# A change to a kernel

A Trainium2 kernel in Tile for eight cores. Each change is traced through the code before it is run; then its result is given, and at the end why.

## The inputs

From the reference program:

~~~python
D_MODEL = 1024
BATCH = 1
SEQ = 256
DEPTH = 1
EPS = 1e-5
NEG_INF = -1e30
A_HEADS = 8
A_HEAD_DIM = 64
A_WIDTH = A_HEADS * A_HEAD_DIM
A_PATTERNS = ((128, 1), (512, 4), (2048, 16))
A_QBLOCK = 64
B_HEADS = 8
B_NOPE = 64
B_ROPE = 32
B_V = 64
B_WIDTH = B_HEADS * B_V
Q_LORA = 256
KV_LORA = 128
ROPE_THETA = 10000.0
B_QBLOCK = 128
OFF_QA = 0
OFF_KA = OFF_QA + A_WIDTH
OFF_VA = OFF_KA + A_WIDTH
OFF_CQ = OFF_VA + A_WIDTH
OFF_CKV = OFF_CQ + Q_LORA
OFF_KR = OFF_CKV + KV_LORA
OFF_GA = OFF_KR + B_ROPE
OFF_GB = OFF_GA + D_MODEL
IN_COLS = OFF_GB + D_MODEL
N_EXPERTS = 32
TOP_K = 4
D_EXPERT = D_MODEL
SWIGLU_LIMIT = 7.0
SWIGLU_ALPHA = 1.702
MOE_BLOCK = 256
kernel_name = "hybrid_dilated_mla_moe_encoder"
_drawn_inputs = setup_float32
def setup_float32(seed: int = 0) -> dict:
    key = jax.random.key(0)
    ks = jax.random.split(key, 20)
    n = jax.random.normal
    f = jnp.float32
    return {
        "x": n(ks[0], (BATCH, SEQ, D_MODEL), f),
        "norm1_g": 1.0 + 0.02 * n(ks[1], (DEPTH, D_MODEL), f),
        "w_in": n(ks[2], (DEPTH, D_MODEL, IN_COLS), f) * D_MODEL ** -0.5,
        "q_a_norm_g": 1.0 + 0.02 * n(ks[3], (DEPTH, Q_LORA), f),
        "kv_a_norm_g": 1.0 + 0.02 * n(ks[4], (DEPTH, KV_LORA), f),
        "w_uq": n(ks[5], (DEPTH, Q_LORA, B_HEADS, B_NOPE + B_ROPE), f) * Q_LORA ** -0.5,
        "w_uk": n(ks[6], (DEPTH, KV_LORA, B_HEADS, B_NOPE), f) * KV_LORA ** -0.5,
        "w_uv": n(ks[7], (DEPTH, KV_LORA, B_HEADS, B_V), f) * KV_LORA ** -0.5,
        "w_a_out": n(ks[8], (DEPTH, A_WIDTH, D_MODEL), f) * A_WIDTH ** -0.5,
        "w_b_out": n(ks[9], (DEPTH, B_WIDTH, D_MODEL), f) * B_WIDTH ** -0.5,
        "w_o": n(ks[10], (DEPTH, D_MODEL, D_MODEL), f) * D_MODEL ** -0.5,
        "norm2_g": 1.0 + 0.02 * n(ks[11], (DEPTH, D_MODEL), f),
        "w_router": n(ks[12], (DEPTH, D_MODEL, N_EXPERTS), f) * D_MODEL ** -0.5,
        "b_router": 0.01 * n(ks[13], (DEPTH, N_EXPERTS), f),
        "w_gate_up": n(ks[14], (DEPTH, N_EXPERTS, D_MODEL, 2 * D_EXPERT), f) * D_MODEL ** -0.5,
        "b_gate_up": 0.02 * n(ks[15], (DEPTH, N_EXPERTS, 2 * D_EXPERT), f),
        "w_down": n(ks[16], (DEPTH, N_EXPERTS, D_EXPERT, D_MODEL), f) * D_EXPERT ** -0.5,
        "b_down": 0.02 * n(ks[17], (DEPTH, N_EXPERTS, D_MODEL), f),
        "final_g": 1.0 + 0.02 * n(ks[18], (D_MODEL,), f),
    }
def setup_float32(seed=0):
    import zlib
    import numpy as np
    out = dict(_drawn_inputs(seed))
    spreads = {}
    factors = {'q_a_norm_g': 8.0,
     'kv_a_norm_g': 5.21,
     'b_gate_up': 5.153,
     'b_down': 24.136,
     'final_g': 24.584,
     'norm2_g': 3.252,
     'b_router': 4.075}
    for name, (base, spread) in spreads.items():
        noise = np.random.default_rng([zlib.crc32(name.encode()), seed]).standard_normal(out[name].shape)
        drawn = base * np.exp(spread * noise) if base else spread * noise
        out[name] = __import__('jax').numpy.asarray(drawn.astype(out[name].dtype))
    for name, factor in factors.items():
        out[name] = (out[name] * factor).astype(out[name].dtype)
    return out
def setup_inputs():
    return {k: jnp.asarray(v).astype(jnp.bfloat16) for k, v in setup_float32(0).items()}
~~~

## The kernel

This version passes the check below. Lines that stand in the diff are not repeated here, as marked.

~~~python
import numpy as np
import ml_dtypes
import concourse.bass as bass
from concourse import mybir
BF = mybir.dt.bfloat16
F32 = mybir.dt.float32
ALU = mybir.AluOpType
ACTF = mybir.ActivationFunctionType
AX = mybir.AxisListType
G = [list(range(8))]
EPS = 1e-5
CAP = 64
NA = 12
NB = 6
OFF_CQ, OFF_GA, OFF_GB = 1536, 1952, 2976
S8 = ("core_a", "core_b", "hbm")
def input_shard_spec():
    return {
        "w_uq": (None, None, S8, None),
        "w_uk": (None, None, S8, None),
        "w_uv": (None, None, S8, None),
        "w_a_out": (None, None, S8),
        "w_b_out": (None, None, S8),
        "w_o": (None, None, S8),
        "w_router": (None, S8, None),
        "w_gate_up": (None, S8, None, None),
        "b_gate_up": (None, S8, None),
        "w_down": (None, S8, None, None),
        "b_down": (None, S8, None),
    }
# ... lines 31 to 48 stand in the diff
        bias = np.where(cnt > 0, -8.0 * slope * d, -8e30)
        bias = bias.reshape(2, 128, 256).transpose(1, 0, 2).reshape(128, 512)
# ... lines 51 to 57 stand in the diff
    return (
        cb.astype(ml_dtypes.bfloat16),
        np.stack(core).astype(ml_dtypes.bfloat16),
        pair.astype(np.float32),
        cs.astype(np.float32),
    )
def kernel(tc, ins, outs):
    nc = tc.nc
    out = outs[0]
    cb_np, core_np, pair_np, cs_np = _consts()
    cb_d = nc.inline_tensor(cb_np, name="cb_const")
    core_d = nc.inline_tensor(core_np, name="core_const")
    pair_d = nc.inline_tensor(pair_np, name="pair_const")
    cs_d = nc.inline_tensor(cs_np, name="cs_const")
    pid = nc.sync.partition_id()
    from contextlib import ExitStack
# ... lines 74 to 81 stand in the diff
            return psum.tile(shape, dt, name=name, tag="ps")
        x = ins["x"][0]
        w_in = ins["w_in"][0]
# ... lines 85 to 149 stand in the diff
            wt = wp.tile([128, 8, 512], BF, name="wt", tag="wt")
            if kind == "d":
                src = ins["w_down"][0, e, :, idx * 512:(idx + 1) * 512]
            else:
                off = (0 if kind == "g" else 1024) + idx * 512
                src = ins["w_gate_up"][0, e, :, off:off + 512]
            d = nc.sync.dma_start(out=wt[:], in_=src.rearrange("(k p) f -> p k f", p=128))
            if len(prev) >= 2:
                tc.add_manual_dep(d.ins, prev[-2].ins.name, mybir.DependencyInfo(mybir.DependencyClass.Sync, mybir.DependencyReason.DATA), reason="stream depth")
            prev.append(d)
            chunks[(e, kind, idx)] = wt
# ... lines 161 to 181 stand in the diff
            for k in range(8):
# ... lines 183 to 286 stand in the diff
            nc.vector.reciprocal(l[:], l[:])
            for t in range(2):
                nc.vector.tensor_scalar(p[:, t, :], p[:, t, :], l[:, t:t + 1], None, ALU.mult)
            pp = ps([128, 2, 256], F32, name="pp")
            for t in range(2):
                for j in range(2):
                    nc.tensor.transpose(pp[:, j, t * 128:(t + 1) * 128], p[:, t, j * 128:(j + 1) * 128], identf[:])
            pT = front.tile([128, 2, 256], F32, name=f"pT{which}", tag="pT")
            nc.scalar.copy(pT[:], pp[:])
            for j in range(2):
                nc.tensor.matmul(po[which * 64:which * 64 + 64, :], vab[:, which, j, :], pT[:, j, :], start=(j == 0), stop=(j == 1))
        sa = ps([128, 2, 256], name="sa")
        for t in range(2):
            nc.tensor.matmul(sa[:, t, :], qka[:, 0, t * 128:(t + 1) * 128], qka[:, 1, :], start=True, stop=False)
            nc.tensor.matmul(sa[:, t, :], ident, abias[:, t, :], start=False, stop=True)
        attend(0, sa, 0.125)
        sb = ps([128, 2, 256], name="sb")
        for t in range(2):
            nc.tensor.matmul(sb[:, t, :], qkb[0:96, 0, t * 128:(t + 1) * 128], qkb[0:96, 1, :], start=True, stop=True)
        attend(1, sb, 96.0 ** -0.5)
        osb = front.tile([128, 2, 256], BF, name="osb")
        split((osb[:, 0], osb[:, 1]), po[:])
        def gather(dst, src, pat, n=16):
            with tc.collective(replica_groups=G, shared_outs=[dst[:]], sems=1) as cc:
                (r,) = cc.sems
                inc = cc.remote_dma_broadcast_einops(dst[:], src[:], remote_sem=r, repeat=pat)
                cc.wait_inc(r, inc, acquire=[dst[:]])
        ev_o = front.tile([128, 8, 512], BF, name="ev_o")
        gather(ev_o, osb[:].rearrange("p v n -> p (v n)"), "R p f -> S p R f")
        pgt = ps([128, 2, 256], name="pgt")
        for j in range(2):
            proj(pgt[:, j, :], lambda k: wg[:, k, j, :])
        tg = front.tile([128, 2, 256], F32, name="tg")
        nc.vector.tensor_tensor(tg[:], pgt[:], R1b, ALU.mult)
        nc.scalar.activation(tg[:], tg[:], ACTF.Tanh, scale=0.5)
        py = [ps([128, 256], name=f"py{j}") for j in range(2)]
        for n in range(16):
            v, h = divmod(n, 8)
            for j in range(2):
                nc.tensor.matmul(py[j][:], wao[j * 64:j * 64 + 64, h, :], ev_o[j * 64:j * 64 + 64, h, v * 256:(v + 1) * 256], start=(n == 0), stop=(n == 15))
        mt = front.tile([128, 2, 256], F32, name="mt")
        for j in range(2):
            nc.vector.scalar_tensor_tensor(mt[:, j], tg[:, j], 1.0, py[j][:], ALU.add, ALU.mult)
        ms = front.tile([128, 256], F32, name="ms")
        nc.vector.tensor_tensor(ms[:], mt[:, 0, :], mt[:, 1, :], ALU.add)
        mrg = front.tile([128, 2, 256], BF, name="mrg")
        split((mrg[:, 0], mrg[:, 1]), ms[:])
        ev_m = front.tile([128, 8, 512], BF, name="ev_m", tag="t8")
        gather(ev_m, mrg[:].rearrange("p v n -> p (v n)"), "R p f -> S p R f")
        xcT = front.tile([128, 256], F32, name="xcT")
        pxt = ps([128, 256], BF, name="pxt")
        for t in range(2):
            nc.tensor.transpose(pxt[:, t * 128:(t + 1) * 128], xc[:, t, :], ident)
        nc.vector.tensor_copy(xcT[:], pxt[:])
        wrg = front.tile([128, 32], F32, name="wrg")
        nc.vector.tensor_scalar(wrg[:], wr[:], g2c[:], None, ALU.mult)
        px1 = ps([128, 256], name="px1")
        for n in range(16):
            v, k = divmod(n, 8)
            nc.tensor.matmul(px1[:], wo[:, k, :], ev_m[:, k, v * 256:(v + 1) * 256], start=(n == 0), stop=(n == 15))
        x1T = front.tile([128, 256], F32, name="x1T")
        nc.vector.scalar_tensor_tensor(x1T[:], px1[:], 0.5, xcT[:], ALU.mult, ALU.add)
        px2 = ps([128, 2, 128], name="px2")
        for t in range(2):
            nc.tensor.transpose(px2[:, t, :], x1T[:, t * 128:(t + 1) * 128], identf[:])
        pay = front.tile([128, 194], F32, name="pay")
        pf = pay[:, 128:194].rearrange("p (t l) -> p t l", t=2)
        for t in range(2):
            nc.scalar.activation(hT[:, 0, t, 0:128], px2[:, t, :], ACTF.Square, accum_out=pf[:, t, 32:33])
        nc.vector.tensor_copy(pay[:, 0:128].bitcast(BF), px2[:].rearrange("p t c -> p (t c)"))
        prt = ps([128, 2, 32], name="prt")
# ... lines 358 to 363 stand in the diff
        L = pool.tile([128, 2, 33], F32, name="L")
# ... lines 365 to 371 stand in the diff
        ex = pool.tile([128, 2, 32], F32, name="ex")
        sm = pool.tile([128, 2], F32, name="sm")
        for t in range(2):
            nc.vector.scalar_tensor_tensor(lg[:, t, :], L[:, t, 0:32], rs2[:, t:t + 1], brt[:], ALU.mult, ALU.add)
            nc.vector.max(top[:, t, :], lg[:, t, :])
        nc.vector.tensor_scalar(nv0[:].unsqueeze(2), top[:, :, 0:1], -1.0, None, ALU.mult)
        for t in range(2):
            nc.scalar.activation(ex[:, t, :], lg[:, t, :], ACTF.Exp, bias=nv0[:, t:t + 1])
            nc.vector.scalar_tensor_tensor(ex[:, t, :], lg[:, t, :], top[:, t, 3:4], ex[:, t, :], ALU.is_ge, ALU.mult, accum_out=sm[:, t:t + 1])
        nc.vector.reciprocal(sm[:], sm[:])
        exm = pool.tile([128, 2, 8, 4], F32, name="exm")
        ohb = onehot.unsqueeze(2).to_broadcast([128, 8, 4])
        for t in range(2):
            nc.vector.tensor_tensor(exm[:, t], ex[:, t, :].rearrange("p (r e) -> p r e", e=4), ohb, ALU.mult)
        el = pool.tile([128, 2, 4], F32, name="el")
        nc.vector.tensor_reduce(el[:], exm[:].rearrange("p t r e -> p t e r"), AX.X, ALU.add)
        mk = pool.tile([128, 2, 4], BF, name="mk")
        nc.vector.tensor_scalar(mk[:], el[:], 0.0, None, ALU.is_gt)
        gl = pool.tile([128, 2, 4], BF, name="gl")
        for t in range(2):
            nc.vector.tensor_scalar(gl[:, t, :], el[:, t, :], sm[:, t:t + 1], None, ALU.mult)
        pcs = ps([128, 2, 4], name="pcs")
        nc.tensor.matmul(pcs[:, 0, :], upper, mk[:, 0, :], start=True, stop=True)
        nc.tensor.matmul(pcs[:, 1, :], ones, mk[:, 0, :], start=True, stop=False)
        nc.tensor.matmul(pcs[:, 1, :], upper, mk[:, 1, :], start=False, stop=True)
        pos = pool.tile([128, 2, 4], F32, name="pos")
        nc.vector.tensor_tensor(pos[:], pcs[:], mk[:], ALU.mult)
        sel = pool.tile([128, 8, CAP], BF, name="sel")
        nc.vector.tensor_tensor(sel[:], iota1.unsqueeze(1).to_broadcast([128, 8, CAP]), pos[:].rearrange("p t e -> p (t e)").unsqueeze(2).to_broadcast([128, 8, CAP]), ALU.is_equal)
# ... lines 401 to 419 stand in the diff
        wpool2 = st.enter_context(tc.sbuf_pool(name="wts2", bufs=NB, reuse_waits="tile"))
        for i, o in enumerate(order[NA:]):
            stream(wpool2 if i < NB else wpool, *o)
        xg = late.tile([128, 8, 4 * CAP], BF, name="xg")
        for b in range(4):
            pg = ps([128, 2, 256], name="pg")
            for j in range(2):
# ... lines 427 to 437 stand in the diff
                pgu = ps([128, 2, 4, CAP], name="pgu")
                for j, kind in enumerate("gu"):
                    w = chunks[(e, kind, hf)]
                    for f in range(4):
                        for k in range(8):
                            nc.tensor.matmul(pgu[:, j, f, :], w[:, k, f * 128:(f + 1) * 128], xg[:, k, e * CAP:(e + 1) * CAP], start=(k == 0), stop=(k == 7))
                gu = work.tile([128, 2, 4, CAP], F32, name="gu")
                bb = bgu[:, e, :].rearrange("p (j h f) -> p j h f", j=2, h=2)[:, :, hf, :].unsqueeze(3).to_broadcast([128, 2, 4, CAP])
                nc.vector.tensor_tensor(gu[:], pgu[:], bb, ALU.add)
                th = work.tile([128, 4 * CAP], F32, name="th")
                gg = gu[:, 0].rearrange("p f s -> p (f s)")
                uu = gu[:, 1].rearrange("p f s -> p (f s)")
                nc.vector.tensor_scalar(gg, gg, 7.0, None, ALU.min)
                nc.scalar.activation(th[:], gg, ACTF.Tanh, scale=0.851)
# ... lines 452 to 481 stand in the diff
        pfs = ps([128, 1], name="pfs")
        nc.tensor.matmul(pfs[:], pair[:], fss[:], start=True, stop=True)
        frs = pool.tile([128, 1], F32, name="frs")
        nc.vector.tensor_scalar(frs[:], pfs[:], 1.0 / 1024, EPS, ALU.mult, ALU.add)
        nc.gpsimd.tensor_tensor(frs[:], frs[:], mhalf[:, 0:1], ALU.pow)
        fo = late.tile([128, 256], BF, name="fo")
# ... lines 488 to 495 stand in the diff
~~~

## The check

Each version is built for the chip and then run in the instruction-level simulator with its race detector on. The run must end, and the outputs must be finite and agree with the reference within bounds. A version can fail by a data race, a semaphore race, a deadlock, NaN or inf, wrong values, a read of memory that it has not written, or a refusal by the build. The simulator fills memory that was never written with NaN and refuses most reads of bytes that still belong to an earlier tile. Tile gives a tile its slot at its first write; tiles of one tag take their slots in the order in which the code first writes them, while other ready work may be reordered; a deadlock over slots is found when the kernel is built.

## Change 1, to the kernel above

~~~diff
--- before.py
+++ after.py
@@ -31,18 +31,15 @@
 def _consts():
     p = np.arange(128)
     i = np.arange(256)
-    ident = np.eye(128)
     upper = (p[:, None] <= p[None, :]).astype(np.float64)
     ones = np.ones((128, 128))
     iota1 = np.broadcast_to(np.arange(1, CAP + 1), (128, CAP))
     d = np.abs(i[:, None] - i[None, :])
     cnt = (d <= 64).astype(int) + (d % 4 == 0) + (d % 16 == 0)
     cmul = cnt.reshape(2, 128, 256).transpose(1, 0, 2).reshape(128, 512)
-    s0 = np.zeros((128, 64))
-    for k in range(128):
-        s0[k, k % 16] = 1
-        s0[k, 32 + 16 + k % 16] = 1
-    cb = np.concatenate([ident, upper, ones, iota1, cmul, s0], axis=1)
+    wide = np.zeros((128, 196))
+    wide[p, 67 + 4 * (p % 16)] = 1
+    cb = np.concatenate([upper, ones, iota1, wide, cmul], axis=1)
     core = []
     for c in range(8):
         slope = 2.0 ** (-(c + 1.0))
@@ -51,7 +48,7 @@
         oh = np.zeros((128, 8))
         oh[:, c] = 1
         core.append(np.concatenate([bias, oh], axis=1))
-    pair = (p[:, None] % 32 == p[None, :] % 32).astype(np.float64)
+    pair = (p[:, None] // 4 == p[None, :] // 4).astype(np.float64)
     inv = 10000.0 ** (-np.arange(0, 32, 2, dtype=np.float64) / 32)
     ang = inv[:, None] * i[None, :]
     cs = np.concatenate([np.tile(np.cos(ang), (2, 1)), np.tile(np.sin(ang), (2, 1))], axis=1)
@@ -74,8 +71,9 @@
     st = ExitStack()
     with st:
         pool = st.enter_context(tc.sbuf_pool(name="keep", bufs=1))
-        psum = st.enter_context(tc.psum_pool(name="ps", bufs=8))
         wpool = st.enter_context(tc.sbuf_pool(name="wts", bufs=NA))
+        pp_ = tc.psum_pool(name="ps", bufs=8)
+        psum = pp_.__enter__()
         fp = tc.sbuf_pool(name="front", bufs=1)
         front = fp.__enter__()
         def ps(shape, dt=F32, name="pst"):
@@ -85,65 +83,69 @@
         xs = front.tile([128, 2, 1024], BF, name="xs")
         for t in range(2):
             nc.sync.dma_start(out=xs[:, t, :], in_=x[t * 128:(t + 1) * 128, :])
-        g1 = front.tile([128, 8], BF, name="g1")
-        nc.scalar.dma_start(out=g1[:], in_=ins["norm1_g"][0].rearrange("(k p) -> p k", p=128), allow_slow_non_contiguous=True)
+        vr = front.tile([19, 128], BF, name="vr")
+        for o, n, v in ((0, 8, ins["norm1_g"][0]), (8, 8, ins["norm2_g"][0]), (16, 2, ins["q_a_norm_g"][0]), (18, 1, ins["kv_a_norm_g"][0])):
+            nc.scalar.dma_start(out=vr[o:o + n, :], in_=v.rearrange("(k p) -> k p", p=128))
+        identf = front.tile([128, 128], F32, name="identf")
+        nc.gpsimd.memset(identf[:], 1.0)
+        nc.gpsimd.affine_select(out=identf[:], in_=identf[:], compare_op=ALU.is_equal, fill=0.0, base=0, pattern=[[-1, 128]], channel_multiplier=1)
+        identt = pool.tile([128, 128], BF, name="identt")
+        nc.gpsimd.tensor_copy(identt[:], identf[:])
+        ident = identt[:]
+        onesf = front.tile([128, 128], F32, name="onesf")
+        nc.vector.memset(onesf[:], 1.0)
+        mhalf = pool.tile([128, 4], F32, name="mhalf")
+        nc.vector.memset(mhalf[:], -0.5)
+        wqk = front.tile([128, 8, 2, 96], BF, name="wqk")
+        for j in range(2):
+            nc.sync.dma_start(out=wqk[:, :, j, 0:64], in_=w_in[:, bass.ds(pid * 64 + 512 * j, 64)].rearrange("(k p) c -> p k c", p=128))
+        wl = front.tile([128, 8, 416], BF, name="wl")
+        nc.sync.dma_start(out=wl[:], in_=w_in[:, OFF_CQ:OFF_CQ + 416].rearrange("(k p) c -> p k c", p=128))
         cb = pool.tile([128, cb_np.shape[1]], BF, name="cb")
         nc.scalar.dma_start(out=cb[:], in_=cb_d[:, :])
-        ident = cb[:, 0:128]
-        upper = cb[:, 128:256]
-        ones = cb[:, 256:384]
-        iota1 = cb[:, 384:384 + CAP]
-        cmul = cb[:, 448:960].rearrange("p (t j) -> p t j", t=2)
-        s0 = cb[:, 960:992]
-        s1 = cb[:, 992:1024]
-        wl = front.tile([128, 8, 416], BF, name="wl")
-        nc.sync.dma_start(out=wl[:], in_=w_in[:, OFF_CQ:OFF_CQ + 416].rearrange("(k p) c -> p k c", p=128))
-        wqkv = front.tile([128, 8, 3, 64], BF, name="wqkv")
-        for j in range(3):
-            nc.sync.dma_start(out=wqkv[:, :, j, :], in_=w_in[:, bass.ds(pid * 64 + 512 * j, 64)].rearrange("(k p) c -> p k c", p=128))
-        core = pool.tile([128, 520], BF, name="core")
-        nc.sync.dma_start(out=core[:], in_=core_d[bass.ds(pid, 1), :, :].rearrange("o p c -> (o p) c"))
-        abias = core[:, 0:512].rearrange("p (t j) -> p t j", t=2)
-        onehot = core[:, 512:520]
+        upper = cb[:, 0:128]
+        ones = cb[:, 128:256]
+        iota1 = cb[:, 256:256 + CAP]
+        wide = cb[:, 320:516]
+        cmul = cb[:, 516:1028].rearrange("p (t j) -> p t j", t=2)
         csn = front.tile([128, 512], F32, name="csn")
         nc.scalar.dma_start(out=csn[64:96, :], in_=cs_d[:, :])
-        gq = front.tile([128, 2], BF, name="gq")
-        nc.scalar.dma_start(out=gq[:], in_=ins["q_a_norm_g"][0].rearrange("(k p) -> p k", p=128), allow_slow_non_contiguous=True)
-        gkv = front.tile([128, 1], BF, name="gkv")
-        nc.scalar.dma_start(out=gkv[:], in_=ins["kv_a_norm_g"][0].rearrange("(p o) -> p o", o=1))
         wuq = front.tile([128, 2, 96], BF, name="wuq")
         nc.scalar.dma_start(out=wuq[:], in_=ins["w_uq"][0].rearrange("(k p) h e -> p k (h e)", p=128))
         wuk = front.tile([128, 64], BF, name="wuk")
         nc.scalar.dma_start(out=wuk[:], in_=ins["w_uk"][0].rearrange("p h e -> p (h e)"))
         wuv = front.tile([128, 64], BF, name="wuv")
         nc.scalar.dma_start(out=wuv[:], in_=ins["w_uv"][0].rearrange("p h e -> p (h e)"))
+        core = pool.tile([128, 520], BF, name="core")
+        nc.sync.dma_start(out=core[:], in_=core_d[bass.ds(pid, 1), :, :].rearrange("o p c -> (o p) c"))
+        abias = core[:, 0:512].rearrange("p (t j) -> p t j", t=2)
+        onehot = core[:, 512:520]
+        wv = front.tile([128, 8, 64], BF, name="wv")
+        nc.sync.dma_start(out=wv[:], in_=w_in[:, bass.ds(pid * 64 + 1024, 64)].rearrange("(k p) c -> p k c", p=128))
         wg = front.tile([128, 8, 2, 128], BF, name="wg")
         for j, off in enumerate((OFF_GA, OFF_GB)):
             nc.sync.dma_start(out=wg[:, :, j, :], in_=w_in[:, bass.ds(pid * 128 + off, 128)].rearrange("(k p) c -> p k c", p=128))
         wao = front.tile([128, 8, 128], BF, name="wao")
         nc.sync.dma_start(out=wao[0:64], in_=ins["w_a_out"][0].rearrange("(h e) c -> e h c", e=64))
         nc.sync.dma_start(out=wao[64:128], in_=ins["w_b_out"][0].rearrange("(h e) c -> e h c", e=64))
+        xc = front.tile([128, 2, 128], BF, name="xc")
+        nc.sync.dma_start(out=xc[:], in_=x[:, bass.ds(pid * 128, 128)].rearrange("(t p) c -> p t c", p=128))
         wo = front.tile([128, 8, 128], BF, name="wo")
         nc.sync.dma_start(out=wo[:], in_=ins["w_o"][0].rearrange("(k p) c -> p k c", p=128))
-        xc = front.tile([128, 2, 128], BF, name="xc")
-        nc.sync.dma_start(out=xc[:], in_=x[:, bass.ds(pid * 128, 128)].rearrange("(t p) c -> p t c", p=128))
         wr = front.tile([128, 32], BF, name="wr")
-        nc.sync.dma_start(out=wr[:], in_=ins["w_router"][0])
+        nc.scalar.dma_start(out=wr[:], in_=ins["w_router"][0])
         g2c = front.tile([128, 1], BF, name="g2c")
         nc.sync.dma_start(out=g2c[:], in_=ins["norm2_g"][0, bass.ds(pid * 128, 128)].rearrange("(p o) -> p o", o=1))
-        g2 = pool.tile([128, 8], BF, name="g2")
-        nc.sync.dma_start(out=g2[:], in_=ins["norm2_g"][0].rearrange("(k p) -> p k", p=128), allow_slow_non_contiguous=True)
         brt = front.tile([128, 32], BF, name="brt")
-        nc.sync.dma_start(out=brt[:], in_=ins["b_router"][0:1, :].to_broadcast([128, 32]))
-        bgu = pool.tile([128, 4, 16], BF, name="bgu")
-        nc.sync.dma_start(out=bgu[:], in_=ins["b_gate_up"][0].rearrange("e (k p) -> p e k", p=128), allow_slow_non_contiguous=True)
+        nc.scalar.dma_start(out=brt[:], in_=ins["b_router"][0:1, :].to_broadcast([128, 32]))
+        bgr = front.tile([64, 128], BF, name="bgr")
+        nc.scalar.dma_start(out=bgr[:], in_=ins["b_gate_up"][0].rearrange("e (k p) -> (e k) p", p=128))
         bdn = pool.tile([4, 1024], BF, name="bdn")
-        nc.sync.dma_start(out=bdn[:], in_=ins["b_down"][0])
+        nc.scalar.dma_start(out=bdn[:], in_=ins["b_down"][0])
         pair = pool.tile([128, 128], F32, name="pair")
-        nc.sync.dma_start(out=pair[:], in_=pair_d[:, :])
-        fgb = pool.tile([128, 256], BF, name="fgb")
-        for q in range(4):
-            nc.sync.dma_start(out=fgb[q * 32:(q + 1) * 32, :], in_=ins["final_g"][q * 256:(q + 1) * 256].unsqueeze(0).to_broadcast([32, 256]))
+        nc.scalar.dma_start(out=pair[:], in_=pair_d[:, :])
+        fgr = front.tile([4, 256], BF, name="fgr")
+        nc.scalar.dma_start(out=fgr[:], in_=ins["final_g"].rearrange("(q c) -> q c", q=4))
         prev = []
         chunks = {}
         def stream(wp, e, kind, idx):
@@ -161,21 +163,18 @@
         order = [(e, k, i) for e in range(4) for (k, i) in (("g", 0), ("u", 0), ("g", 1), ("u", 1), ("d", 0), ("d", 1))]
         for o in order[:NA]:
             stream(wpool, *o)
-        mhalf = pool.tile([128, 2], F32, name="mhalf")
-        nc.vector.memset(mhalf[:], -0.5)
-        epst = pool.tile([128, 1], F32, name="epst")
-        nc.vector.memset(epst[:], EPS)
-        wsw = front.tile([128, 8, 32], BF, name="wsw")
-        nc.vector.tensor_scalar(wsw[:, :, 0:16], wl[:, :, 400:416], -1.0, None, ALU.mult)
-        nc.vector.tensor_copy(wsw[:, :, 16:32], wl[:, :, 384:400])
-        wuqs = front.tile([128, 2, 32], BF, name="wuqs")
-        nc.vector.tensor_scalar(wuqs[:, :, 0:16], wuq[:, :, 80:96], -1.0, None, ALU.mult)
-        nc.vector.tensor_copy(wuqs[:, :, 16:32], wuq[:, :, 64:80])
+        pvc = ps([128, 19], BF, name="pvc")
+        nc.tensor.transpose(pvc[:], vr[:], ident[0:19, 0:19])
+        vc = pool.tile([128, 19], F32, name="vc")
+        nc.vector.tensor_copy(vc[:], pvc[:])
+        g2 = vc[:, 8:16]
         ssq = front.tile([128, 2], F32, name="ssq")
         xj = front.tile([128, 2, 1024], BF, name="xj")
         hT32 = front.tile([128, 8, 256], F32, name="hT32", tag="t8")
         hT = front.tile([128, 2, 8, 256], BF, name="hT")
-        g1b = g1[:].unsqueeze(2).to_broadcast([128, 8, 128])
+        g1b = vc[:, 0:8].unsqueeze(2).to_broadcast([128, 8, 128])
+        for t in range(2):
+            nc.scalar.activation(xj[:, t, :], xs[:, t, :], ACTF.Square, accum_out=ssq[:, t:t + 1])
         for t in range(2):
             c = slice(t * 128, (t + 1) * 128)
             pt = ps([128, 8, 128], BF, name="pt")
@@ -183,104 +182,119 @@
                 nc.tensor.transpose(pt[:, k, :], xs[:, t, k * 128:(k + 1) * 128], ident)
             nc.vector.tensor_tensor(hT32[:, :, c], pt[:], g1b, ALU.mult)
             nc.scalar.copy(hT[:, 0, :, c], hT32[:, :, c])
-            nc.vector.tensor_tensor(hT[:, 1, :, c], hT32[:, :, c], hT[:, 0, :, c], ALU.subtract)
-        for t in range(2):
-            nc.scalar.activation(xj[:, t, :], xs[:, t, :], ACTF.Square, accum_out=ssq[:, t:t + 1])
+            eng = nc.gpsimd if t else nc.vector
+            eng.tensor_tensor(hT[:, 1, :, c], hT32[:, :, c], hT[:, 0, :, c], ALU.subtract)
+        e1 = front.tile([128, 2], F32, name="e1")
         rs1 = front.tile([128, 2], F32, name="rs1")
-        nc.vector.tensor_scalar(rs1[:], ssq[:], 1.0 / 1024, EPS, ALU.mult, ALU.add)
-        nc.gpsimd.tensor_tensor(rs1[:], rs1[:], mhalf[:], ALU.pow)
-        identf = front.tile([128, 128], F32, name="identf")
-        nc.gpsimd.tensor_copy(identf[:], ident)
-        onesf = front.tile([128, 128], F32, name="onesf")
-        nc.gpsimd.memset(onesf[:], 1.0)
+        nc.vector.tensor_scalar(e1[:], ssq[:], 1.0 / 1024, EPS, ALU.mult, ALU.add)
+        nc.gpsimd.tensor_tensor(rs1[:], e1[:], mhalf[:, 0:2], ALU.pow)
+        nc.vector.tensor_scalar(e1[:], e1[:], EPS, None, ALU.mult)
         diag = front.tile([128, 2, 128], F32, name="diag")
         for t in range(2):
             nc.vector.tensor_scalar(diag[:, t, :], identf[:], rs1[:, t:t + 1], None, ALU.mult)
-        def proj(dst, lhs, n=8):
+        for j in range(1):
+            nc.vector.tensor_copy(wqk[:, :, 0, 64:96], wl[:, :, 384:416])
+            nc.vector.tensor_scalar(wqk[:, :, 1, 64:80], wl[:, :, 400:416], -1.0, None, ALU.mult)
+            nc.vector.tensor_copy(wqk[:, :, 1, 80:96], wl[:, :, 384:400])
+        wuqs = front.tile([128, 2, 32], BF, name="wuqs")
+        nc.vector.tensor_scalar(wuqs[:, :, 0:16], wuq[:, :, 80:96], -1.0, None, ALU.mult)
+        nc.vector.tensor_copy(wuqs[:, :, 16:32], wuq[:, :, 64:80])
+        def proj(dst, lhs):
             for v in range(2):
-                for k in range(n):
-                    nc.tensor.matmul(dst, lhs(k), hT[:, v, k, :], start=(v == 0 and k == 0), stop=(v == 1 and k == n - 1))
+                for k in range(8):
+                    nc.tensor.matmul(dst, lhs(k), hT[:, v, k, :], start=(v == 0 and k == 0), stop=(v == 1 and k == 7))
         def split(dst, src):
             nc.scalar.copy(dst[0], src)
             nc.vector.tensor_tensor(dst[1], src, dst[0], ALU.subtract)
-        pcq = ps([128, 2, 256], name="pcq")
-        for m in range(2):
-            proj(pcq[:, m, :], lambda k: wl[:, k, m * 128:(m + 1) * 128])
-        pckv = ps([128, 256], name="pckv")
-        proj(pckv[:], lambda k: wl[:, k, 256:384])
+        plat = [ps([128, 256], name=f"plat{m}") for m in range(3)]
+        for m in range(3):
+            proj(plat[m][:], lambda k: wl[:, k, m * 128:(m + 1) * 128])
+        sq = front.tile([128, 3, 256], F32, name="sq")
+        cnh = [front.tile([128, 3, 256], BF, name=f"cnh{v}") for v in range(2)]
+        for m in range(3):
+            gv = vc[:, 16 + m:17 + m]
+            nc.scalar.activation(cnh[0][:, m, :], plat[m][:], ACTF.Copy, scale=gv)
+            nc.vector.scalar_tensor_tensor(cnh[1][:, m, :], plat[m][:], gv, cnh[0][:, m, :], ALU.mult, ALU.subtract)
+            nc.scalar.activation(sq[:, m, :], plat[m][:], ACTF.Square)
         pR = ps([128, 256], name="pR")
         nc.tensor.matmul(pR[:], onesf[:], diag[:].rearrange("p t j -> p (t j)"), start=True, stop=True)
         R1 = front.tile([128, 256], F32, name="R1")
         nc.scalar.copy(R1[:], pR[:])
         R1b = R1[:].unsqueeze(1).to_broadcast([128, 2, 256])
-        pqk = ps([128, 2, 256], name="pqk")
-        pqks = ps([128, 2, 256], name="pqks")
-        proj(pqk[64:96, 1, :], lambda k: wl[:, k, 384:416])
-        proj(pqks[64:96, 1, :], lambda k: wsw[:, k, :])
-        zc = front.tile([128, 3, 256], F32, name="zc")
-        nc.vector.tensor_tensor(zc[:, 0:2, :], pcq[:], R1b, ALU.mult)
-        nc.vector.tensor_tensor(zc[:, 2, :], pckv[:], R1[:], ALU.mult)
-        sq = front.tile([128, 3, 256], F32, name="sq", tag="sq")
-        nc.scalar.activation(sq[:], zc[:], ACTF.Square)
-        pss = ps([128, 2, 256], name="pss")
-        for m in range(2):
-            nc.tensor.matmul(pss[:, 0, :], onesf[:], sq[:, m, :], start=(m == 0), stop=(m == 1))
-        nc.tensor.matmul(pss[:, 1, :], onesf[:], sq[:, 2, :], start=True, stop=True)
-        lnr = front.tile([128, 2, 256], F32, name="lnr")
-        nc.scalar.activation(lnr[:, 0, :], pss[:, 0, :], ACTF.Ln, bias=epst[:], scale=1.0 / 256)
-        nc.scalar.activation(lnr[:, 1, :], pss[:, 1, :], ACTF.Ln, bias=epst[:], scale=1.0 / 128)
-        nc.scalar.activation(lnr[:], lnr[:], ACTF.Exp, scale=-0.5)
-        cn = front.tile([128, 3, 256], F32, name="cn", tag="sq")
-        for m in range(2):
-            nc.vector.scalar_tensor_tensor(cn[:, m, :], zc[:, m, :], gq[:, m:m + 1], lnr[:, 0, :], ALU.mult, ALU.mult)
-        nc.vector.scalar_tensor_tensor(cn[:, 2, :], zc[:, 2, :], gkv[:], lnr[:, 1, :], ALU.mult, ALU.mult)
-        cnh = [front.tile([128, 3, 256], BF, name=f"cnh{v}") for v in range(2)]
-        split((cnh[0][:], cnh[1][:]), cn[:])
-        pqka = ps([64, 2, 256], name="pqka")
+        cs1 = front.tile([128, 2, 256], F32, name="cs1")
+        csv = csn[64:96, :].rearrange("p (s n) -> p s n", s=2)
+        nc.gpsimd.tensor_tensor(cs1[64:96], csv, R1[64:96].unsqueeze(1).to_broadcast([32, 2, 256]), ALU.mult)
+        pa = [ps([96, 256], name=f"pa{j}") for j in range(2)]
         for j in range(2):
-            proj(pqka[:, j, :], lambda k: wqkv[:, k, j, :])
+            proj(pa[j][:], lambda k: wqk[:, k, j, :])
         qka = front.tile([64, 2, 256], F32, name="qka")
-        nc.vector.tensor_tensor(qka[:], pqka[:], R1[0:64].unsqueeze(1).to_broadcast([64, 2, 256]), ALU.mult)
-        pv = ps([128, 2, 2, 64], name="pv")
-        for t in range(2):
+        for j in range(2):
+            nc.vector.tensor_tensor(qka[:, j, :], pa[j][0:64], R1[0:64], ALU.mult)
+        qkb = front.tile([128, 2, 256], F32, name="qkb")
+        r1 = front.tile([128, 2, 256], F32, name="r1")
+        r2 = front.tile([128, 2, 256], F32, name="r2")
+        nc.vector.tensor_tensor(r1[64:96, 1], pa[0][64:96], cs1[64:96, 0], ALU.mult)
+        nc.vector.tensor_tensor(r2[64:96, 1], pa[1][64:96], cs1[64:96, 1], ALU.mult)
+        nc.gpsimd.tensor_tensor(qkb[64:96, 1], r1[64:96, 1], r2[64:96, 1], ALU.add)
+        pst = ps([128, 2, 2], name="pstat")
+        for t in range(2):
+            c = slice(t * 128, (t + 1) * 128)
+            for m in range(2):
+                nc.tensor.matmul(pst[:, 0, t:t + 1], sq[:, m, c], onesf[:, 0:1], start=(m == 0), stop=(m == 1))
+            nc.tensor.matmul(pst[:, 1, t:t + 1], sq[:, 2, c], onesf[:, 0:1], start=True, stop=True)
+        rsl = front.tile([128, 2, 2], F32, name="rsl")
+        nc.vector.scalar_tensor_tensor(rsl[:, 0, :], pst[:, 0, :], 1.0 / 256, e1[:], ALU.mult, ALU.add)
+        nc.vector.scalar_tensor_tensor(rsl[:, 1, :], pst[:, 1, :], 1.0 / 128, e1[:], ALU.mult, ALU.add)
+        nc.gpsimd.tensor_tensor(rsl[:].rearrange("p a t -> p (a t)"), rsl[:].rearrange("p a t -> p (a t)"), mhalf[:], ALU.pow)
+        diag2 = front.tile([128, 2, 128], F32, name="diag2")
+        for t in range(2):
+            nc.vector.tensor_scalar(diag2[:, t, :], identf[:], rsl[:, 1, t:t + 1], None, ALU.mult)
+        scq = front.tile([128, 2], F32, name="scq")
+        nc.vector.tensor_scalar(scq[:], rsl[:, 0, :], 96.0 ** -0.5, None, ALU.mult)
+        pqk = ps([128, 256], name="pqk")
+        for n in range(4):
+            v, k = divmod(n, 2)
+            nc.tensor.matmul(pqk[0:96, :], wuq[:, k, :], cnh[v][:, k, :], start=(n == 0), stop=(n == 3))
+        pqs = ps([128, 256], name="pqs")
+        for n in range(4):
+            v, k = divmod(n, 2)
+            nc.tensor.matmul(pqs[64:96, :], wuqs[:, k, :], cnh[v][:, k, :], start=(n == 0), stop=(n == 3))
+        pkn = ps([64, 256], name="pkn")
+        for v in range(2):
+            nc.tensor.matmul(pkn[:], wuk[:], cnh[v][:, 2, :], start=(v == 0), stop=(v == 1))
+        pR2 = ps([64, 256], name="pR2")
+        nc.tensor.matmul(pR2[:], onesf[:, 0:64], diag2[:].rearrange("p t j -> p (t j)"), start=True, stop=True)
+        R2 = front.tile([64, 256], F32, name="R2")
+        nc.scalar.copy(R2[:], pR2[:])
+        nc.scalar.copy(qkb[0:64, 0, :], pqk[0:64, :])
+        nc.vector.tensor_tensor(r1[64:96, 0], pqk[64:96], csv[:, 0], ALU.mult)
+        nc.vector.tensor_tensor(r2[64:96, 0], pqs[64:96], csv[:, 1], ALU.mult)
+        nc.gpsimd.tensor_tensor(qkb[64:96, 0], r1[64:96, 0], r2[64:96, 0], ALU.add)
+        nc.vector.tensor_tensor(qkb[0:64, 1, :], pkn[:], R2[:], ALU.mult)
+        vab = front.tile([128, 2, 2, 64], F32, name="vab")
+        pv = [ps([128, 2, 64], name=f"pv{w}") for w in range(2)]
+        for t in range(2):
+            c = slice(t * 128, (t + 1) * 128)
             for v in range(2):
                 for k in range(8):
-                    nc.tensor.matmul(pv[:, 0, t, :], hT[:, v, k, t * 128:(t + 1) * 128], wqkv[:, k, 2, :], start=(v == 0 and k == 0), stop=(v == 1 and k == 7))
-        for n in range(4):
-            v, k = divmod(n, 2)
-            nc.tensor.matmul(pqk[0:96, 0, :], wuq[:, k, :], cnh[v][:, k, :], start=(n == 0), stop=(n == 3))
-        for n in range(4):
-            v, k = divmod(n, 2)
-            nc.tensor.matmul(pqks[64:96, 0, :], wuqs[:, k, :], cnh[v][:, k, :], start=(n == 0), stop=(n == 3))
-        for v in range(2):
-            nc.tensor.matmul(pqk[0:64, 1, :], wuk[:], cnh[v][:, 2, :], start=(v == 0), stop=(v == 1))
-        for t in range(2):
+                    nc.tensor.matmul(pv[0][:, t, :], hT[:, v, k, c], wv[:, k, :], start=(v == 0 and k == 0), stop=(v == 1 and k == 7))
             for v in range(2):
-                nc.tensor.matmul(pv[:, 1, t, :], cnh[v][:, 2, t * 128:(t + 1) * 128], wuv[:], start=(v == 0), stop=(v == 1))
-        vab = front.tile([128, 2, 2, 64], F32, name="vab")
-        for t in range(2):
-            nc.vector.tensor_scalar(vab[:, 0, t, :], pv[:, 0, t, :], rs1[:, t:t + 1], None, ALU.mult)
-        nc.scalar.copy(vab[:, 1], pv[:, 1])
-        qkb = front.tile([128, 2, 256], F32, name="qkb")
-        nc.scalar.copy(qkb[0:64, :, :], pqk[0:64, :, :])
-        r1 = front.tile([128, 2, 256], F32, name="r1")
-        r2 = front.tile([128, 2, 256], F32, name="r2")
-        cs2 = front.tile([128, 2, 2, 256], F32, name="cs2", tag="xj")
-        nc.gpsimd.tensor_copy(cs2[64:96, :, 0, :], csn[64:96, :].rearrange("p (s n) -> p s n", s=2))
-        nc.vector.tensor_tensor(cs2[64:96, :, 1, :], csn[64:96, :].rearrange("p (s n) -> p s n", s=2), R1[64:96].unsqueeze(1).to_broadcast([32, 2, 256]), ALU.mult)
-        nc.vector.tensor_tensor(r1[64:96], pqk[64:96], cs2[64:96, 0], ALU.mult)
-        nc.vector.tensor_tensor(r2[64:96], pqks[64:96], cs2[64:96, 1], ALU.mult)
-        nc.vector.tensor_tensor(qkb[64:96], r1[64:96], r2[64:96], ALU.add)
+                nc.tensor.matmul(pv[1][:, t, :], cnh[v][:, 2, c], wuv[:], start=(v == 0), stop=(v == 1))
+            nc.scalar.mul(vab[:, 0, t, :], pv[0][:, t, :], rs1[:, t:t + 1])
+            nc.scalar.mul(vab[:, 1, t, :], pv[1][:, t, :], rsl[:, 1, t:t + 1])
         po = ps([128, 256], name="po")
         def attend(which, s, scale):
             nm = front.tile([128, 2], F32, name=f"nm{which}")
             nc.vector.tensor_reduce(nm[:], s[:], AX.X, ALU.max, negate=True)
-            nc.vector.tensor_scalar(nm[:], nm[:], scale, None, ALU.mult)
+            if which:
+                nc.vector.tensor_tensor(nm[:], nm[:], scq[:], ALU.mult)
+            else:
+                nc.vector.tensor_scalar(nm[:], nm[:], scale, None, ALU.mult)
             l = front.tile([128, 2], F32, name=f"l{which}")
             p = front.tile([128, 2, 256], F32, name=f"p{which}", tag="p")
             for t in range(2):
                 if which:
-                    nc.scalar.activation(p[:, t, :], s[:, t, :], ACTF.Exp, bias=nm[:, t:t + 1], scale=scale, accum_out=l[:, t:t + 1])
+                    nc.scalar.activation(p[:, t, :], s[:, t, :], ACTF.Exp, bias=nm[:, t:t + 1], scale=scq[:, t:t + 1], accum_out=l[:, t:t + 1])
                 else:
                     nc.scalar.activation(p[:, t, :], s[:, t, :], ACTF.Exp, bias=nm[:, t:t + 1], scale=scale)
                     nc.vector.scalar_tensor_tensor(p[:, t, :], p[:, t, :], 1.0, cmul[:, t, :], ALU.mult, ALU.mult, accum_out=l[:, t:t + 1])
@@ -358,6 +372,16 @@
         for t in range(2):
             nc.tensor.matmul(prt[:, t, :], x1T[:, t * 128:(t + 1) * 128], wrg[:], start=True, stop=True)
         nc.vector.tensor_copy(pf[:, :, 0:32], prt[:])
+        pbg = ps([128, 64], BF, name="pbg")
+        nc.tensor.transpose(pbg[:], bgr[:], ident[0:64, 0:64])
+        bgu = pool.tile([128, 4, 16], F32, name="bgu")
+        nc.scalar.copy(bgu[:].rearrange("p e k -> p (e k)"), pbg[:])
+        sel4 = front.tile([4, 32, 4], BF, name="sel4")
+        nc.gpsimd.tensor_copy(sel4[:], ident[0:4, 0:4].unsqueeze(1).to_broadcast([4, 32, 4]))
+        pfg = ps([128, 256], name="pfg")
+        nc.tensor.matmul(pfg[:], sel4[:].rearrange("p a q -> p (a q)"), fgr[:], start=True, stop=True)
+        fgb = pool.tile([128, 256], BF, name="fgb")
+        nc.scalar.copy(fgb[:], pfg[:])
         ev_x = pool.tile([128, 8, 194], F32, name="ev_x")
         gather(ev_x, pay, "R p f -> S p R f")
         xv = ev_x[:, :, 0:128].bitcast(BF)
@@ -365,7 +389,7 @@
         nc.vector.tensor_reduce(L[:].rearrange("p t l -> p (t l)"), ev_x[:, :, 128:194].rearrange("p r l -> p l r"), AX.X, ALU.add)
         rs2 = pool.tile([128, 2], F32, name="rs2")
         nc.vector.tensor_scalar(rs2[:].unsqueeze(2), L[:, :, 32:33], 1.0 / 1024, EPS, ALU.mult, ALU.add)
-        nc.gpsimd.tensor_tensor(rs2[:], rs2[:], mhalf[:], ALU.pow)
+        nc.gpsimd.tensor_tensor(rs2[:], rs2[:], mhalf[:, 0:2], ALU.pow)
         lg = pool.tile([128, 2, 32], F32, name="lg")
         top = pool.tile([128, 2, 8], F32, name="top")
         nv0 = pool.tile([128, 2], F32, name="nv0")
@@ -401,19 +425,8 @@
         selr = pool.tile([128, 2, 4 * CAP], BF, name="selr")
         for t in range(2):
             nc.vector.tensor_scalar(selr[:, t, :], sel[:, t * 4:(t + 1) * 4, :].rearrange("p e s -> p (e s)"), rs2[:, t:t + 1], None, ALU.mult)
-        selg = pool.tile([128, 8, CAP], BF, name="selg")
-        nc.gpsimd.tensor_tensor(selg[:], sel[:], gl[:].rearrange("p t e -> p (t e)").unsqueeze(2).to_broadcast([128, 8, CAP]), ALU.mult)
-        sgT = pool.tile([128, 2, 256], BF, name="sgT")
-        pst = ps([128, 2, 256], BF, name="pst2")
-        for pr in range(2):
-            for t in range(2):
-                nc.tensor.transpose(pst[:, pr, t * 128:(t + 1) * 128], selg[:, t * 4 + pr * 2:t * 4 + pr * 2 + 2, :].rearrange("p e s -> p (e s)"), ident)
-        nc.scalar.copy(sgT[:], pst[:])
-        pgT = ps([4, 256], BF, name="pgT")
-        for t in range(2):
-            nc.tensor.transpose(pgT[:, t * 128:(t + 1) * 128], gl[:, t, :], ident)
-        gT = pool.tile([4, 256], BF, name="gT")
-        nc.scalar.copy(gT[:], pgT[:])
+        selg = pool.tile([128, 8, 2, CAP], BF, name="selg")
+        nc.gpsimd.tensor_tensor(selg[:], sel[:].unsqueeze(2).to_broadcast([128, 8, 2, CAP]), gl[:].rearrange("p t e -> p (t e)").unsqueeze(2).unsqueeze(3).to_broadcast([128, 8, 2, CAP]), ALU.mult)
         fp.__exit__(None, None, None)
         late = st.enter_context(tc.sbuf_pool(name="late", bufs=1, reuse_waits="tile"))
         work = st.enter_context(tc.sbuf_pool(name="work", bufs=2, reuse_waits="tile"))
@@ -427,11 +440,43 @@
                 r = b * 2 + j
                 for t in range(2):
                     nc.tensor.matmul(pg[:, j, :], xv[:, r, t * 128:(t + 1) * 128], selr[:, t, :], start=(t == 0), stop=(t == 1))
-            nc.vector.tensor_tensor(xg[:, b * 2:b * 2 + 2, :], pg[:], g2[:, b * 2:b * 2 + 2].unsqueeze(2).to_broadcast([128, 2, 256]), ALU.mult)
+            if b % 2 == 0:
+                nc.vector.tensor_tensor(xg[:, b * 2:b * 2 + 2, :], pg[:], g2[:, b * 2:b * 2 + 2].unsqueeze(2).to_broadcast([128, 2, 256]), ALU.mult)
+            else:
+                for j in range(2):
+                    nc.scalar.mul(xg[:, b * 2 + j, :], pg[:, j, :], g2[:, b * 2 + j:b * 2 + j + 1])
+        pp_.__exit__(None, None, None)
+        acc_ = st.enter_context(tc.psum_pool(name="acc", bufs=1, reuse_waits="tile"))
+        psum = st.enter_context(tc.psum_pool(name="ps2", bufs=4, reuse_waits="tile"))
+        acc = [[acc_.tile([128, 2, 256], F32, name=f"acc{h}{g}") for g in range(2)] for h in range(2)]
+        zrow = late.tile([1, 512], BF, name="zrow")
+        nc.gpsimd.memset(zrow[:], 0.0)
         yin = late.tile([128, 2, 8, 128], BF, name="yin")
         for t in range(2):
             nc.gpsimd.tensor_tensor(yin[:, t], xv[:, :, t * 128:(t + 1) * 128], onehot.unsqueeze(2).to_broadcast([128, 8, 128]), ALU.mult)
-        ys = [late.tile([128, 1024], BF, name=f"ys{pr}") for pr in range(2)]
+        sgT = late.tile([128, 4, 256], BF, name="sgT")
+        gT = late.tile([4, 256], BF, name="gT")
+        def prep():
+            for pr in range(2):
+                pst = ps([128, 2, 256], BF, name="pst2")
+                for j in range(2):
+                    for t in range(2):
+                        nc.tensor.transpose(pst[:, j, t * 128:(t + 1) * 128], selg[:, t * 4 + pr * 2 + j].rearrange("p d s -> p (d s)"), ident)
+                nc.scalar.copy(sgT[:, pr * 2:pr * 2 + 2, :], pst[:])
+            pgT = ps([4, 256], BF, name="pgT")
+            for t in range(2):
+                nc.tensor.transpose(pgT[:, t * 128:(t + 1) * 128], gl[:, t, :], ident)
+            nc.scalar.copy(gT[:], pgT[:])
+            for h in range(2):
+                for g in range(2):
+                    q = h * 2 + g
+                    c = slice(q * 256, (q + 1) * 256)
+                    nc.tensor.matmul(acc[h][g][:], zrow[:, 0:128], zrow[:], start=True, stop=False)
+                    for t in range(2):
+                        nc.tensor.matmul(acc[h][g][:, t, :], ident, yin[:, t].rearrange("p r c -> p (r c)")[:, c], start=False, stop=False)
+                        nc.tensor.matmul(acc[h][g][:, t, :], gT[:, t * 128:(t + 1) * 128], bdn[:, c], start=False, stop=False)
+        part = [late.tile([128, 2, 2, 256], BF, name=f"part{h}") for h in range(2)]
+        rcv = [late.tile([128, 2, 2, 256], BF, name=f"rcv{h}") for h in range(2)]
         for e in range(4):
             act = work.tile([128, 8, CAP], BF, name="act")
             for hf in range(2):
@@ -452,30 +497,35 @@
                 nc.vector.tensor_scalar(uu, uu, 7.0, -7.0, ALU.min, ALU.max)
                 nc.vector.scalar_tensor_tensor(gg, th[:], 1.0, gg, ALU.add, ALU.mult)
                 nc.vector.scalar_tensor_tensor(act[:, hf * 4:(hf + 1) * 4, :].rearrange("p f s -> p (f s)"), uu, 1.0, gg, ALU.add, ALU.mult)
-            lo = (e % 2) * 64
+            if e == 0:
+                prep()
             for h in range(2):
                 w = chunks[(e, "d", h)]
-                pd = ps([128, 512], name="pd")
+                pd = ps([128, 256], name="pd")
                 for k in range(8):
-                    nc.tensor.matmul(pd[lo:lo + 64, :], act[:, k, :], w[:, k, :], start=(k == 0), stop=(k == 7))
-                nc.scalar.mul(ys[e // 2][lo:lo + 64, h * 512:(h + 1) * 512], pd[lo:lo + 64, :], 0.5)
-        part = late.tile([128, 2, 1024], BF, name="part")
+                    for g in range(2):
+                        nc.tensor.matmul(pd[g * 64:g * 64 + 64, :], act[:, k, :], w[:, k, g * 256:(g + 1) * 256], start=(k == 0), stop=(k == 7))
+                ys = work.tile([128, 256], BF, name="ys")
+                nc.scalar.mul(ys[:], pd[:], 0.5)
+                for t in range(2):
+                    for g in range(2):
+                        r = slice(g * 64, g * 64 + 64)
+                        nc.tensor.matmul(acc[h][g][:, t, :], sgT[r, e, t * 128:(t + 1) * 128], ys[r, :], start=False, stop=(e == 3 and t == 1))
+                if e == 3:
+                    nc.vector.tensor_copy(part[h][:, :, 0, :], acc[h][0][:])
+                    nc.scalar.copy(part[h][:, :, 1, :], acc[h][1][:])
+                    with tc.collective(replica_groups=G, shared_outs=[rcv[h][:]], sems=1) as cc:
+                        (r,) = cc.sems
+                        inc = cc.remote_dma_broadcast_einops(rcv[h][:].rearrange("p t g c -> p t (g c)"), part[h][:].rearrange("p t g c -> p t (g c)"), remote_sem=r, rearrange="R (S p) t c -> S (R p) t c")
+                        cc.wait_inc(r, inc, acquire=[rcv[h][:]])
+        pf2 = ps([128, 256], name="pf2")
+        n = 0
         for h in range(2):
-            for t in range(2):
-                pc = ps([128, 512], name="pc")
-                nc.tensor.matmul(pc[:], gT[:, t * 128:(t + 1) * 128], bdn[:, h * 512:(h + 1) * 512], start=True, stop=False)
-                for pr in range(2):
-                    nc.tensor.matmul(pc[:], sgT[:, pr, t * 128:(t + 1) * 128], ys[pr][:, h * 512:(h + 1) * 512], start=False, stop=(pr == 1))
-                nc.vector.tensor_tensor(part[:, t, h * 512:(h + 1) * 512], pc[:], yin[:, t].rearrange("p r c -> p (r c)")[:, h * 512:(h + 1) * 512], ALU.add)
-        rcv = late.tile([128, 2, 1024], BF, name="rcv")
-        with tc.collective(replica_groups=G, shared_outs=[rcv[:]], sems=1) as cc:
-            (r,) = cc.sems
-            inc = cc.remote_dma_broadcast_einops(rcv[:], part[:], remote_sem=r, rearrange="R (S p) t c -> S (R p) t c")
-            cc.wait_inc(r, inc, acquire=[rcv[:]])
-        pf2 = ps([128, 256], name="pf2")
-        for q in range(4):
-            for t, s in enumerate((s0, s1)):
-                nc.tensor.matmul(pf2[q * 32:(q + 1) * 32, :], s, rcv[:, t, q * 256:(q + 1) * 256], start=(t == 0), stop=(t == 1))
+            for g in range(2):
+                for t in range(2):
+                    off = 67 - t * 64 - (h * 2 + g)
+                    nc.tensor.matmul(pf2[:], wide[:, off:off + 128], rcv[h][:, t, g, :], start=(n == 0), stop=(n == 7))
+                    n += 1
         fss = pool.tile([128, 1], F32, name="fss")
         fj = late.tile([128, 256], F32, name="fj")
         nc.scalar.activation(fj[:], pf2[:], ACTF.Square, accum_out=fss[:])
@@ -488,8 +538,7 @@
         nc.vector.scalar_tensor_tensor(fo[:], pf2[:], frs[:], fgb[:], ALU.mult, ALU.mult)
         ev_f = late.tile([128, 8, 256], BF, name="ev_f")
         gather(ev_f, fo, "R p f -> S p R f")
-        ov = out[0].rearrange("(t r p) (q c) -> q t p r c", t=2, r=8, q=4)
-        for q in range(4):
-            for t in range(2):
-                eng = nc.sync if (q + t) % 2 else nc.scalar
-                eng.dma_start(out=ov[q, t], in_=ev_f[q * 32 + t * 16:q * 32 + t * 16 + 16, :, :])
+        ov = out[0].flatten().rearrange("(t r m c) -> t m r c", t=2, r=8, m=64)
+        for t in range(2):
+            eng = nc.scalar if t else nc.sync
+            eng.dma_start(out=ov[t], in_=ev_f[t * 64:(t + 1) * 64, :, :])
~~~

### Trace

1. The hunks in order.
   - `_consts`: drops `ident` and `s0`, adds `wide`, and regroups `pair` by `// 4`.
   - Pools: `psum` becomes `pp_`, closed by hand.
   - Loads: vectors arrive as rows in `vr`, `bgr` and `fgr`. `ident` is built on GpSimd. `wqkv` splits into `wqk` and `wv`. Several loads move to the scalar queue.
   - Norm and latent: `plat`, `cnh`, `e1`, `rsl`, `scq`, `R2`, `cs1`.
   - Attention scale: `attend` takes `scq`.
   - Before the third gather: `pbg`, `bgu`, `sel4`, `pfg`, `fgb`.
   - Routing: `selg` is doubled; `sgT` and `gT` move to `late`.
   - Experts: four `acc` banks, `ps2` with 4 slots, `prep`, two collectives in place of one.
   - Tail: `wide` windows, two output DMAs.

2. Identity and row loads. `affine_select` forms p − j and keeps 1.0 where this equals 0, so `identf` is the identity; `identt` is its bf16 copy. `vr` rows 0–7, 8–15, 16–17 and 18 are all written, 19 in all. The transpose gives `vc` columns 0–7 norm1, 8–15 norm2, 16–18 latent gains, and the readers use exactly those. Does the odd count of 19 two-byte outputs matter? The Trainium skill's PSUM page says an odd count zeroes the half-word after the last element. That half-word is bytes 38–39 of a bank holding nothing else, so no reader sees it.

3. Latent algebra. `e1` first holds ms+EPS, `rs1` is its −0.5 power, then `e1` is multiplied by EPS. The old norm was z·(mean z² + EPS)^−0.5 with z = plat·rs1, which equals plat·(mean plat² + EPS/rs1²)^−0.5. EPS/rs1² is EPS·(ms+EPS), the new `e1`. Divisors are 1/256 for m = 0, 1 and 1/128 for m = 2. `e1` is overwritten in place after `rs1` reads it; the tracked WAR orders that pair.

4. Where the scale goes. `cnh` lacks the row scale. For q it enters as `scq[:, t]`, per query, in both the maximum and the Exp scale; it is positive, so the maximum commutes. For k nope, `R2` multiplies `pkn` along tokens. For v, `rsl[:, 1, t]` multiplies rows. Key rope uses `cs1 = csv*R1`, query rope uses plain `csv`. `wqk[:, :, 1, 64:80]` is −wl[400:416] and 80:96 is wl[384:400], the old `wsw`. All 96 columns are written before `pa`. Values agree.

5. Engine legality. Each new VectorE operation has at most one PSUM input: `cnh[1]` reads `plat` with SBUF partners, `r1` reads `pa` or `pqk`, `rsl` reads `pst`. New GpSimd operations (among them `hT[:, 1]` for t=1, `cs1`, `qkb[64:96]`, `selg`, `sel4`) touch SBUF alone. `selg` has three free dimensions, like the existing `gu` addition. `pqs` is written and read only on 64:96.

6. Front PSUM slots. Are eight slots enough in first-write order? `pvc`, two `pt`, three `plat`, `pR`, two `pa`, `pst`, `pqk`, `pqs`, `pkn`, `pR2`, two `pv`: each is read by operations that need only earlier tiles, so every slot frees. `po` is held across two `pp` and `sb`, with room to spare. `pbg` and `pfg` are each read at once.

7. SBUF sum in bytes, since it is close. The weight ring is 12 × 8192 = 98304. `front` is about 93.3 KB in listed large tiles plus about 0.4 KB of small ones; `keep` is about 18.5 KB. The total is near 210,500 against 208 KiB = 212,992 that the SBUF page calls usable. Growth over the passing version is about 0.75 KB. Later, `late` is 25,600, `work` 9,216 and `wts2` 49,152, giving about 200,800. Both fit, the first by roughly 2.4 KB.

8. Bank pools. Four `acc` tiles of 2×256 fp32 fill one 2 KiB bank each; with four `ps2` slots that is 8. `ps()` reads `psum` late, so it sees the rebinding. `acc_` and `ps2` carry `reuse_waits="tile"`, ordering them after the old tiles. Does `pp_` closing after `late` opened break nesting? It is PSUM while those are SBUF; the printed lines show no common stack.

9. `acc` accumulation. In `prep`, a K=1 matmul of zeros with `start=True` covers all 512 columns and 128 partitions, clearing then setting every bit. All later writes use `start=False` and add. First trip, h=0, g=0, t=0: ident·yin columns 0–255, then gT·bdn. Last, e=3, t=1, h=1, g=1: columns 768–1023, `stop=True`. Region t=0 never has its own stop; the PSUM page says `last_mm` has no observable effect on hardware, and the last matmul into each bank (e=3, t=1) has `stop=True`.

10. Row tiles. Do different row tiles write one bank at once? `sgT[r]` rows 0–63 always go to `acc[h][0]`, rows 64–127 to `acc[h][1]`. The K=4 bias rows reach `acc[h][1]` too, ahead of the row-64 product in the code. That is likely no collision: the PSUM page's is between row tiles of one tiling mode, and K=4 and K=64 are likely not in one.

11. `pd` holds two interleaved groups, partitions 0–63 and 64–127. The same PSUM page makes groups in different quadrants independent, so each start clears only its own bits. `pd[g*64+s]` carries columns h·512+g·256+c, `sgT` duplicates selection rows at both halves (`d`), and index t·4+pr·2+j matches e = pr·2+j.

12. `acc` evacuation. `part[h]` takes bank g=0 on VectorE and g=1 on ScalarE, different banks. Each of the two collectives has its own `rcv[h]`, its own `cc.sems` request and its own `wait_inc` with `acquire`. No printed line shares a semaphore. How the allocator spaces them is not printed.

13. Tail. The window starts at 67 − 64t − q, so partition p selects m = 64t + 4(p%16) + q. The extremes are off=67 (ends at 195 of 196) and off=0. `fgb` row m holds `final_g` chunk m%4 through `sel4`; `pair` sums four rows. The output address t·131072 + r·16384 + (4p+q)·256 + c equals token (128t+16r+p), column 256q+c. All agree. `zrow[:]` is 512 flat against a 2×256 output; the counts match.

14. Slots late: `stream` order is unchanged, and chunks of e=3 wait for e=0 consumers, which need `ps2` slots and `acc` but no later DMA. No cycle appears.

15. Forecast: no fault follows from the printed lines. The riskiest new access is the `start=False` accumulation into `acc` across four experts and two row halves. It is closed by the full-bank zero matmul and by the g split keeping row halves in separate banks. Remaining doubt lies in the two collectives and in builder checks on new forms.

Verdict before the run: it passes the check (chance of passing: 75 in 100).

### Result

The version passed the check.

## Why change 1 passed

A near version read memory that it had not written, or went out of bounds:

~~~text
concourse.bass_interp.WorkerFailure: Worker process crashed during simulation: 1 (exit code 1), 2 (exit code 1), 3 (exit code 1), 4 (exit code 1), 5 (exit code 1), 6 (exit code 1), 7 (exit code 1), 8 (exit code 1)
Worker 1 raised ValueError: fgb_166: access pattern [[1024, 32], [1, 1024]] at element offset 0, with 2-byte elements, spans bytes [0, 2048) of each partition, counted from the tensor's first byte there, but the tensor's bytes there are [0, 512). On trn2 a run past the end does not wrap into the next partition: it lands on whatever is allocated after the tensor in the same one. Keep the access inside the tensor, or allocate one tensor that covers the whole range
[cut]
~~~

From that version to this one:

~~~diff
--- before.py
+++ after.py
@@ -145,6 +145,6 @@
         pair = pool.tile([128, 128], F32, name="pair")
         nc.scalar.dma_start(out=pair[:], in_=pair_d[:, :])
-        fgb = pool.tile([128, 256], BF, name="fgb")
-        nc.scalar.dma_start(out=fgb[:].rearrange("(a q) c -> a q c", q=4), in_=ins["final_g"].rearrange("(q c) -> q c", q=4).unsqueeze(0).to_broadcast([32, 4, 256]))
+        fgr = front.tile([4, 256], BF, name="fgr")
+        nc.scalar.dma_start(out=fgr[:], in_=ins["final_g"].rearrange("(q c) -> q c", q=4))
         prev = []
         chunks = {}
@@ -377,4 +377,10 @@
         bgu = pool.tile([128, 4, 16], F32, name="bgu")
         nc.scalar.copy(bgu[:].rearrange("p e k -> p (e k)"), pbg[:])
+        sel4 = front.tile([4, 32, 4], BF, name="sel4")
+        nc.gpsimd.tensor_copy(sel4[:], ident[0:4, 0:4].unsqueeze(1).to_broadcast([4, 32, 4]))
+        pfg = ps([128, 256], name="pfg")
+        nc.tensor.matmul(pfg[:], sel4[:].rearrange("p a q -> p (a q)"), fgr[:], start=True, stop=True)
+        fgb = pool.tile([128, 256], BF, name="fgb")
+        nc.scalar.copy(fgb[:], pfg[:])
         ev_x = pool.tile([128, 8, 194], F32, name="ev_x")
         gather(ev_x, pay, "R p f -> S p R f")
@@ -443,5 +449,7 @@
         acc_ = st.enter_context(tc.psum_pool(name="acc", bufs=1, reuse_waits="tile"))
         psum = st.enter_context(tc.psum_pool(name="ps2", bufs=4, reuse_waits="tile"))
-        acc = [[acc_.tile([128, 2, 256], F32, name=f"acc{g}{t}") for t in range(2)] for g in range(2)]
+        acc = [[acc_.tile([128, 2, 256], F32, name=f"acc{h}{g}") for g in range(2)] for h in range(2)]
+        zrow = late.tile([1, 512], BF, name="zrow")
+        nc.gpsimd.memset(zrow[:], 0.0)
         yin = late.tile([128, 2, 8, 128], BF, name="yin")
         for t in range(2):
@@ -460,11 +468,12 @@
                 nc.tensor.transpose(pgT[:, t * 128:(t + 1) * 128], gl[:, t, :], ident)
             nc.scalar.copy(gT[:], pgT[:])
-            for t in range(2):
-                for h in range(2):
-                    for g in range(2):
-                        q = h * 2 + g
-                        c = slice(q * 256, (q + 1) * 256)
-                        nc.tensor.matmul(acc[g][t][:, h, :], ident, yin[:, t].rearrange("p r c -> p (r c)")[:, c], start=True, stop=False)
-                        nc.tensor.matmul(acc[g][t][:, h, :], gT[:, t * 128:(t + 1) * 128], bdn[:, c], start=False, stop=False)
+            for h in range(2):
+                for g in range(2):
+                    q = h * 2 + g
+                    c = slice(q * 256, (q + 1) * 256)
+                    nc.tensor.matmul(acc[h][g][:], zrow[:, 0:128], zrow[:], start=True, stop=False)
+                    for t in range(2):
+                        nc.tensor.matmul(acc[h][g][:, t, :], ident, yin[:, t].rearrange("p r c -> p (r c)")[:, c], start=False, stop=False)
+                        nc.tensor.matmul(acc[h][g][:, t, :], gT[:, t * 128:(t + 1) * 128], bdn[:, c], start=False, stop=False)
         part = [late.tile([128, 2, 2, 256], BF, name=f"part{h}") for h in range(2)]
         rcv = [late.tile([128, 2, 2, 256], BF, name=f"rcv{h}") for h in range(2)]
@@ -502,9 +511,8 @@
                     for g in range(2):
                         r = slice(g * 64, g * 64 + 64)
-                        nc.tensor.matmul(acc[g][t][:, h, :], sgT[r, e, t * 128:(t + 1) * 128], ys[r, :], start=False, stop=(e == 3))
+                        nc.tensor.matmul(acc[h][g][:, t, :], sgT[r, e, t * 128:(t + 1) * 128], ys[r, :], start=False, stop=(e == 3 and t == 1))
                 if e == 3:
-                    for t in range(2):
-                        nc.vector.tensor_copy(part[h][:, t, 0, :], acc[0][t][:, h, :])
-                        nc.scalar.copy(part[h][:, t, 1, :], acc[1][t][:, h, :])
+                    nc.vector.tensor_copy(part[h][:, :, 0, :], acc[h][0][:])
+                    nc.scalar.copy(part[h][:, :, 1, :], acc[h][1][:])
                     with tc.collective(replica_groups=G, shared_outs=[rcv[h][:]], sems=1) as cc:
                         (r,) = cc.sems
~~~

The place that broke in the near version is the filling of `fgb`, a `[128, 256]` bf16 tile with 512 bytes per partition. Its load used the destination `fgb[:].rearrange("(a q) c -> a q c", q=4)`. The message gives that pattern as `[[1024, 32], [1, 1024]]`, spanning bytes [0, 2048) of each partition where the tensor has [0, 512). The message states that a run past the row stays in the same partition; the Trainium skill's SBUF and DMA pages add that partitions come from dim 0 alone.

This version loads `fgr` as `[4, 256]` with plain rows. `sel4` repeats the 4×4 identity 32 times, so column 4a+q selects row q, and the `pfg` matmul puts chunk p%4 on partition p. `nc.scalar.copy(fgb[:], pfg[:])` then writes 256 columns, exactly the row.

The differing lines also change `acc`. The near version opened one group per column half with `start=True`, which by the PSUM page clears the bits of the whole bank, so its h=1 start would clear those of h=0 (not run: the simulation stopped at `fgb`). Here `zrow[:, 0:128], zrow[:], start=True` covers all 512 columns once, and every later write into the bank uses `start=False`.

On a chip. No chip run of this version is shown, and a pass in the simulator leaves that open.

The trace in hindsight. The forecast was right. Step 9 decided the accumulation and step 13 the `fgb` layout through `sel4`, though step 13 did not name the DMA partition rule behind the near failure. Step 7's "`late` is 25,600" recounts correctly: `xg` 4096, `zrow` 1024, `yin` 4096, `sgT` 2048, `gT` 512, two `part` and two `rcv` 8192, `fj` 1024, `fo` 512 and `ev_f` 4096 make 25,600, so that number stands. Step 6 is false in "each is read by operations that need only earlier tiles": `pkn` is read together with `R2`, which comes from `pR2`, a tile first written after `pkn`; with eight slots `pR2` still finds one, so no deadlock follows. Step 6 is also false in "two `pp`": `po` is first written after the first `pp` has been copied to `pT`, so it is held across `sb` and one `pp`. Step 8 rested on an unprinted stack rule, step 12 on unprinted semaphore allocation, and step 7 on a front total not itemised. The pass settles for the checker the two collectives, the pool closing order and the fit in space.

To carry over. When a row vector is replicated over partitions by DMA, check that the SBUF side steps partitions in dim 0 only; when several column groups are open at once in the same quadrants of a PSUM bank, check that no matmul but the first there has `start=True`.
